# A change to a kernel

A Trainium2 kernel in raw Bass. Each change is traced through the code before it is run; then its result is given, and at the end why.

## The inputs

From the reference program:

~~~python
D_MODEL = 1024
BATCH = 1
SEQ = 256
DEPTH = 2
GRID_W = 64
CTX_LEN = 256
N_EVEN = (DEPTH + 1) // 2
N_ODD = DEPTH // 2
HEAD_DIM = 64
ATTN_HEADS = 8
KV_HEADS = 2
GQA_GROUP = ATTN_HEADS // KV_HEADS
WINDOW = 128
ATTN_BLOCK = 128
ROPE_BASE = 10000.0
GMLP_GROUPS = 8
GMLP_DIM = 64
CHUNK = 128
Q_W = ATTN_HEADS * HEAD_DIM
KV_W = KV_HEADS * HEAD_DIM
A_W = GMLP_GROUPS * GMLP_DIM
IN_W = Q_W + 2 * KV_W + 2 * A_W
MIX_W = Q_W + A_W
POOL_WINDOWS = (2, 4, 8, 16)
POOL_GROUPS = 4
POOL_DIM = D_MODEL // POOL_GROUPS
PEER_HEADS = 8
PEER_NKEYS = 128
PEER_EXPERTS = PEER_NKEYS * PEER_NKEYS
PEER_TOPK = 16
PEER_DKEY = 256
PEER_DHALF = PEER_DKEY // 2
PEER_BLOCK = 128
N_MOD = 6
EPS = 1e-6
DEPTH_2 = 1
NSA_HEADS = 8
NSA_KV_GROUPS = 2
NSA_HEADS_PER_GROUP = NSA_HEADS // NSA_KV_GROUPS
NSA_HEAD_DIM = 64
CMP_BLOCK = 32
CMP_STRIDE = 16
CMP_RATIO = CMP_BLOCK // CMP_STRIDE
CMP_HIDDEN = 256
SLC_BLOCK = 64
SLC_TOPK = 16
WINDOW_2 = 512
Q_BLOCK = 128
GLA_HEADS = 4
GLA_KEY_DIM = 64
def setup_inputs(seed=0):
    out = dict(first_inputs(seed))
    for name, value in second_inputs(seed + 1).items():
        if name != "x":
            out[name + "_2"] = value
    return out
def setup_inputs(seed=0):
    import zlib
    import numpy as np
    out = dict(_drawn_inputs(seed))
    spreads = {}
    factors = {'attn_sink': 8.0,
     'gmlp_b_s': 3.473,
     'pool_scale': 3.291,
     'cmp_pos_k_2': 64.0,
     'cmp_b1_k_2': 64.0,
     'cmp_b2_k_2': 64.0,
     'cmp_pos_v_2': 31.231,
     'cmp_b1_v_2': 28.04,
     'cmp_b2_v_2': 28.212,
     'gla_norm_g_2': 7.335,
     'b_grp_2': 28.96,
     'b_exp_2': 14.339,
     'g_final_2': 8.439,
     'cmp_w1_k_2': 3.696,
     'cmp_w2_k_2': 3.507,
     'g_ffn_2': 4.641}
    for name, (base, spread) in spreads.items():
        noise = np.random.default_rng([zlib.crc32(name.encode()), seed]).standard_normal(out[name].shape)
        drawn = base * np.exp(spread * noise) if base else spread * noise
        out[name] = __import__('jax').numpy.asarray(drawn.astype(out[name].dtype))
    for name, factor in factors.items():
        out[name] = (out[name] * factor).astype(out[name].dtype)
    return out
~~~

## The kernel

This version passes the check below. Parts that the changes do not touch are left out, as marked.

~~~python
from contextlib import ExitStack
import concourse.bass as bass
import numpy as np
from concourse import mybir
F32 = mybir.dt.float32
U32 = mybir.dt.uint32
I32 = mybir.dt.int32
ALU = mybir.AluOpType
ACT = mybir.ActivationFunctionType
AX = mybir.AxisListType.X
P = 128
T = 256
NT = T // P
D = 1024
KT = D // P
# ... lines 16 to 18 left out
RING = 4
# ... lines 20 to 22 left out
HEAD = 16
# ... lines 24 to 37 left out
COL_AT, COL_W = offsets([
    ("c", 8), ("cctx", 8), ("b_a", 2), ("bs", 8), ("posk", 16), ("posv", 16), ("wsT", 1024), ("keysT", 512),
    ("w2k", 128), ("w2v", 128), ("wr", 288), ("wa2", 256)])
ROW_AT, ROW_W = offsets([
# ... lines 42 to 48 left out
FIRST = (0, 2, 1, 3)
# ... lines 50 to 63 left out
    return sum(NT if name in TILED else 1 for name in earlier) + (t if tag in TILED else 0) + 1
def query_no(l, s):
    return 9 * l + s + 2
def normed(tag, n):
    return NT * NORMS.index(tag) + n
def turned(tag, n):
    return 4 * TURNS.index(tag) + n
# ... lines 71 to 85 stand in the diff
    return GROUPS * l + (n - GSLOTS) // PER + 1
# ... lines 87 to 89 left out
def shape_constants():
# ... lines 91 to 108 left out
    row, col = (t // 64).astype(np.float32), (t % 64).astype(np.float32)
# ... lines 110 to 138 left out
def program(nc, a, out):
    ctx = ExitStack()
    with ctx:
# ... lines 142 to 147 left out
        S = Sems()
        const = sb("const", [P, CONST_W])
        cols = sb("cols", [P, COL_W])
        rows = sb("rows", [P, ROW_W])
# ... lines 152 to 155 left out
        hT = sb("hT", [P, KT, T])
# ... lines 157 to 159 left out
        arena = sb("arena", [P, ARENA])
        bank = [ctx.enter_context(nc.psum_tensor(f"bank{i}", [P, 512], F32)) for i in range(8)]
# ... lines 162 to 186 left out
        ones = cst("ones")
        band = cst("band").rearrange("p (k g t) -> p k g t", k=NT, g=4)
        wsT = col("wsT").rearrange("p (g q) -> p g q", g=8)
        keysT = col("keysT").rearrange("p (l s n) -> p l s n", l=2, s=2)
        wr = col("wr").rearrange("p (k n) -> p k n", k=KT)
        cv = Carve(0)
# ... lines 193 to 200 stand in the diff
        qk = m1(NT, 640)
# ... lines 202 to 210 left out
        tmp1 = m1(NT * 320)
# ... lines 212 to 222 stand in the diff
        G_arena = pe_(4, 2 * D)
# ... lines 224 to 228 left out
        qb = pe_(4, 4, P)
        gx = qb.rearrange("p a b c -> p (a b c)")[:, 0:D].rearrange("p (a b) -> p a b", a=2)
        s16 = [pe_(16, P), gvec[:, :, :].rearrange("p a b -> p (a b)").rearrange("p (a b) -> p a b", b=P)]
# ... lines 232 to 251 left out
        def dealt(name, c, k=KT):
            chunks = DEALT[name]
            at = k * sum(n for _, n in chunks[:c])
            return a[name][:, at:at + k * chunks[c][1]].rearrange("p (k n) -> p k n", k=k)
        loads, slots, freed, wat = [], [], [], {}
        turn = list(range(RING))
        def enter(load, used, k=None):
            turn.append(turn.pop(0 if k is None else turn.index(k)))
            slots.append(turn[-1])
            loads.append(load)
            freed.append(used)
        def stream(tag, aps, used, places=None):
            wat[tag] = len(loads)
            for c, ap in enumerate(aps):
                enter(ap, used(c), places and places[c])
        lent = {}
        def lend(l):
# ... lines 269 to 271 left out
            for k in lent[l]:
                turn.remove(k)
        def regain(l, at):
            turn[at:at] = lent[l]
# ... lines 276 to 294 stand in the diff
        stream("w1k", [dealt("cmp_w1_k_2", 0, 16)], lambda c: ("hid", 1))
        stream("w1v", [dealt("cmp_w1_v_2", 0, 16)], lambda c: ("hid", 2))
        stream("in2_fill", [dealt("w_in_2", c) for c in Z_ORDER[3:8]], lambda i: ("pin2", 2 * i + 8))
        stream("nsa", [dealt("w_proj_nsa_2", 0, 4)], lambda c: ("branch", 4))
        stream("in2_last", [dealt("w_in_2", c) for c in Z_ORDER[8:10]], lambda i: ("pin2", 2 * i + 18))
# ... lines 300 to 309 stand in the diff
                if i >= first:
                    return wat[tag] + i - first
        def slot(i):
            _, k, n = loads[i].shape
            return ring[:, slots[i], 0:k * n].rearrange("p (k n) -> p k n", k=k)
        w_landed = [S[f"w_landed{i}"] for i in range(RING)]
        def wait_weight(eng, i):
            eng.wait_ge(w_landed[slots[i]], 16 * sum(loads[j] is not None and slots[j] == slots[i] for j in range(i + 1)))
# ... lines 318 to 402 left out
        def flat(ap):
            return ap.rearrange("p a b -> p (a b)")
        block = ctx.enter_context(nc.Block())
        @block.sync
        def _(sp):
# ... lines 408 to 417 stand in the diff
                sp.dma_start(gvec[:, i % 2, :], a["gains"][i:i + 1, :].to_broadcast([P, D])).then_inc(g_landed[i % 2], 16)
            def load_weight(i):
                earlier = [j for j in range(i) if slots[j] == slots[i]]
                if earlier:
                    sem, value = freed[earlier[-1]]
                    sp.wait_ge(S[sem], value)
                sp.dma_start(slot(i), loads[i]).then_inc(w_landed[slots[i]], 16)
            def load_weights(tag, n):
                for i in range(wat[tag], wat[tag] + n):
                    load_weight(i)
# ... lines 428 to 436 left out
            sp.dma_start(ctxn, a["ctx"].rearrange("(t p) d -> p t d", p=P)).then_inc(S["in_ctx"], 16)
            load_weight(wat["in1"])
            load_weight(wat["in1"] + 1)
# ... lines 440 to 484 stand in the diff
            load_weights("in2_fill", 5)
            load_weights("nsa", 1)
# ... lines 487 to 491 left out
            sp.wait_ge(S["x_mix"], NT * 3)
# ... lines 493 to 504 left out
        def _(pool):
            for l in range(2):
                for n in range(PICKS * NT):
# ... lines 508 to 512 left out
                    elif n % (2 * HEAD) == 0:
                        pool.wait_ge(S["idx_ready"], 9 * l + n // (2 * HEAD) + 2)
# ... lines 515 to 522 stand in the diff
                        out=gslot(l, n), out_offset=None, in_=a["experts"],
# ... lines 524 to 526 left out
        def _(act_):
# ... lines 528 to 549 left out
            def transposes_out(tag, dst=hT):
                for g in range(4):
# ... lines 552 to 565 stand in the diff
            root_table()
            def first_out(i):
                act_.wait_ge(S["modp"], i + 1)
                act_.activation(mparts[:, i], bank[i % 2][:, :], ACT.Copy).then_inc(S["modp_ev"], 1)
                act_.wait_ge(S["mod"], i + 1)
                c = FIRST[i]
                act_.activation(flat(mod)[:, 512 * c:512 * c + 512], bank[2 + i % 2][:, :], ACT.Copy).then_inc(S["mod_ev"], 1)
# ... lines 573 to 643 left out
            def peer(l):
                tag = f"t2_{l}"
                def enter(t):
                    act_.wait_ge(S["x_mix"], NT * l + t + 1)
                    tile_sum(x, h, t)
                    tile_root(f"n2_{l}", t)
                def turned_out(g):
                    act_.wait_ge(S["turned"], turned(tag, g + 1))
                    act_.activation(hT[:, 4 * (g % 2):4 * (g % 2) + 4, P * (g // 2):P * (g // 2) + P],
                                    bank[g][:, :].rearrange("p (k t) -> p k t", k=4), ACT.Copy).then_inc(S["turned_ev"], 1)
                def query_out(s):
                    act_.wait_ge(S["pq"], query_no(l, s))
                    act_.activation(flat(qb[:, s % 4]), bank[4 + s % 2][:, :], ACT.Copy).then_inc(S["pq_ev"], 1)
                def head_out(hh):
                    act_.wait_ge(S["pq"], 9 * l + hh + 1)
# ... lines 659 to 668 stand in the diff
                def gate_out(m, head=1):
# ... lines 670 to 672 left out
                    act_.activation(part, part, ACT.Exp).then_inc(S["gate_exp"], 1)
# ... lines 674 to 687 stand in the diff
                    act_.wait_ge(S["down_used"], GROUPS * l + j + 1)
# ... lines 689 to 699 left out
                for j in range(GROUPS):
# ... lines 701 to 704 left out
                    if j - 3 in QUERIED:
                        score_out(QUERIED[j - 3])
                    if j == 4:
# ... lines 708 to 718 stand in the diff
                    if l == 0 and (g, i) == (13, 0):
# ... lines 720 to 878 left out
        def _(v):
            link = Chain(v, S["dve_chain"])
            def bc(ap, axis, n):
                ap = ap.unsqueeze(axis)
                shape = list(ap.shape)
                shape[axis] = n
                return ap.to_broadcast(shape)
# ... lines 886 to 906 left out
            def add_tile(t, banks, gain, tag, done):
                for c in range(2):
                    v.wait_ge(S[tag], 2 * t + c + 1)
                    part = x[:, t, 512 * c:512 * c + 512]
                    link(v.tensor_tensor(gt[:, c], bank[banks[c]][:, :], gain[:, 512 * c:512 * c + 512], ALU.mult))
                    ins = v.tensor_tensor(part, part, gt[:, c], ALU.add)
                    if c:
                        ins.then_inc(S[done], 1)
                    else:
                        link(ins)
# ... lines 917 to 951 left out
                v.tensor_copy(both[:, :, k:k + 1], cols[:, 8 * k:8 * k + 8].rearrange("p (a b) -> p a b", b=1)).then_inc(S["cB"], 1)
            v.tensor_copy(cwin[:, :, 31:32], cols[:, 0:8].rearrange("p (a b) -> p a b", b=1)).then_inc(S["cB"], 1)
# ... lines 954 to 960 left out
            for half in range(2):
                v.wait_ge(S["mod_ev"], 2 * half + 2)
                scale = by_half(mod[:, 1], half)
# ... lines 964 to 1064 left out
            def out1(it):
# ... lines 1066 to 1072 left out
                v.tensor_tensor(heads[:, 2 * (it % 2):2 * (it % 2) + 2],
                                bank[6][:, 256 * (it % 2):256 * (it % 2) + 256].rearrange("p (a j d) -> p a j d", a=2, j=2),
                                bc(by_pair_out(ast[:, 5]), 3, 64), ALU.mult).then_inc(S["attn_o"], 1)
            softmax1(0)
            softmax1(1)
# ... lines 1078 to 1091 stand in the diff
            gain_into(mod[:, 4], "norm2_0").then_inc(S["gain_used"], 1)
            v.wait_ge(S["gain_used"], 2)
            def peer(l):
                def start(t):
                    v.wait_ge(S["x_mix"], NT * l + t + 1)
                    tile_mean(f"n2_{l}", t)
# ... lines 1098 to 1111 stand in the diff
                        for hh in range(h0, h1):
                            ins = v.tensor_tensor(cand[:, hh].rearrange("p (a b) -> p a b", a=16),
# ... lines 1114 to 1148 left out
                def down(g):
                    t, hh = g // 8, g % 8
                    for k in range(HEAD):
                        row = gslot(l, HEAD * g + k)[:, 0:D]
# ... lines 1153 to 1171 left out
                            gates(g // 2 + 1)
# ... lines 1173 to 1188 stand in the diff
                        tile_mean("n1_1", 0)
                    if l == 0 and g == 14:
                        v.wait_ge(S["mod_ev"], 16 + 6)
                        gain_into(mod[:, 1], "norm1_1").then_inc(S["gain_used"], 1)
                        pool_scale = wait_gain(v, "pool")
                        v.tensor_tensor(mod[:, 2], mod[:, 2], pool_scale, ALU.mult).then_inc(S["gain_used"], 1)
# ... lines 1195 to 1215 left out
            norm("nmix", x, h, g)
# ... lines 1217 to 1223 stand in the diff
                link(v.tensor_scalar(ang[:, i], cst("inv"), posf[:, i:i + 1], None, ALU.mult))
# ... lines 1225 to 1271 left out
            for t in range(NT):
                link(rope2(qr[:, t, 0:512], z[:, t, Z_Q:Z_Q + 512], rtmp[:, 0:256], 4, t))
# ... lines 1274 to 1279 stand in the diff
            b2k = rows[0:64, ROW_AT["b2k"][0]:ROW_AT["b2k"][0] + 64]
            b2v = rows[0:64, ROW_AT["b2v"][0]:ROW_AT["b2v"][0] + 64]
# ... lines 1282 to 1387 left out
            for i, n in enumerate(HALVES):
                b_first, b_later = halves(flat_b, n)
                first, later = halves(decays[i], n)
# ... lines 1391 to 1405 left out
            for i, n in enumerate(HALVES):
                v.wait_ge(S["lev_exp"], i + 1)
                first, later = halves(decays[i], n)
# ... lines 1409 to 1572 left out
        def _(pe):
            def bc(ap, axis, n):
                ap = ap.unsqueeze(axis)
                shape = list(ap.shape)
                shape[axis] = n
                return ap.to_broadcast(shape)
            def accumulate(dst, pairs):
                for i, (lhsT, rhs) in enumerate(pairs):
                    ins = pe.matmul(dst, lhsT, rhs, start=i == 0, stop=i == len(pairs) - 1)
                return ins
            def tile(ap, t):
                return ap[:, P * t:P * t + P]
# ... lines 1585 to 1587 left out
            def transposes(tag, src, ready, per=1):
                for g in range(4):
# ... lines 1590 to 1594 left out
                    for q in range(4):
# ... lines 1596 to 1609 stand in the diff
                    c, t = k // 2, k % 2
                    if k % 2 == 0:
                        wait_weight(pe, first + c)
# ... lines 1613 to 1615 left out
                    accumulate(bank[4 + k % 4][:, 0:widths[c]], [(tile(hT[:, i], t), w[:, i]) for i in range(KT)]).then_inc(
                        S[tag], 1)
            def quartered(dst, column, w):
                for k in range(2):
                    for j in range(4):
# ... lines 1621 to 1639 stand in the diff
                wait_weight(pe, wat["mod0"] + i)
                if i >= 2:
                    pe.wait_ge(S["modp_ev"], i - 1)
                quartered(bank[i % 2], lambda q: both[:, q], slot(wat["mod0"] + i)).then_inc(S["modp"], 1)
            def first_total(i):
                pe.wait_ge(S["modp_ev"], i + 1)
                if i >= 2:
                    pe.wait_ge(S["mod_ev"], i - 1)
                row = 32 * FIRST[i]
# ... lines 1649 to 1651 left out
            def context_total(i):
# ... lines 1653 to 1656 left out
                row = 32 * FIRST[i]
# ... lines 1658 to 1666 left out
            def in_tiles(*tiles):
                for k in tiles:
                    i, n = wat["in1"] + k // 2, INC[k // 2][1]
                    if k % 2 == 0:
                        wait_weight(pe, i)
                    if k == 3:
                        pe.wait_ge(S["pin1_ev"], 1)
                    elif k == 4:
                        pe.wait_ge(S["a_s_ev"], 4)
                    elif k > 4:
                        pe.wait_ge(S["pin1_ev"], k)
                    accumulate(bank[IN_BANK[k]][:, 0:n], [(tile(hT[:, q], k % 2), slot(i)[:, q]) for q in range(KT)]).then_inc(
# ... lines 1679 to 1690 stand in the diff
            first_part(0)
            pe.wait_ge(S["in_modb"], 64)
# ... lines 1693 to 1701 left out
            pe.wait_ge(S["turned_ev"], turned("t1_0", 4))
            in_tiles(0)
# ... lines 1704 to 1709 stand in the diff
            pe.wait_ge(S["rope1"], 2)
# ... lines 1711 to 1715 left out
            pe.wait_ge(S["turned_ev"], turned("tctx", 4))
# ... lines 1717 to 1724 stand in the diff
                pe.transpose(tile(bank[2], t), qk[:, t, 512:640], ident)
# ... lines 1726 to 1753 left out
            def value1(k):
# ... lines 1755 to 1762 left out
                accumulate(bank[6][:, at:at + 64], [(pT[:, k % 2, b], vals[b]) for b in range(4)]).then_inc(S["a_pv"], 1)
# ... lines 1764 to 1770 stand in the diff
                turn1(4 * it)
                if it < 3:
                    scores1(it + 1, 3)
                for p in range(4):
# ... lines 1775 to 1790 stand in the diff
                gmlp_mix(t)
            pe.wait_ge(S["rows_made"], 1)
            pe.wait_ge(S["a_s_ev"], 16)
            pe.wait_ge(S["pin1_ev"], 8)
            for r in range(8):
                if r >= 4:
                    pe.wait_ge(S["mod_ev"], 8 + r - 3)
                pe.matmul(bank[r % 4][:, :], rows_of(r), mrows, start=True, stop=True).then_inc(S["mod"], 1)
            pe.wait_ge(S["mod_ev"], 16)
# ... lines 1800 to 1806 stand in the diff
                    ins = pe.matmul(bank[4 + k // 2][:, 256 * (k % 2):256 * (k % 2) + 256], tile(h[:, t], k), band[:, t, k // 2],
                                    start=t == 0 and k % 2 == 0, stop=t == NT - 1, skip_group_check=True)
                    if t == NT - 1:
                        ins.then_inc(S["operands"], 1)
            def peer(l):
                tag, ready = f"t2_{l}", f"n2_{l}"
                def turn(t):
                    pe.wait_ge(S["normed"], normed(ready, t + 1))
                    for half in range(2):
                        g = 2 * t + half
                        for q in range(4):
# ... lines 1818 to 1836 stand in the diff
                        ins = pe.matmul(tile(bank[6 + s % 2], k), qb[:, s % 4, k], keysT[:, l, k % 2], start=True, stop=True)
                    ins.then_inc(S["ps"], 1)
                def first_query(hh):
                    i = wat[f"wq{l}"]
                    if hh == 0:
                        wait_weight(pe, i)
                        pe.wait_ge(S["turned_ev"], turned(tag, 2))
                    for k in range(2):
                        ins = accumulate(tile(bank[4 + hh], k),
# ... lines 1846 to 1869 stand in the diff
                    if l == 0 and (g, i) == (BLOCKS - 1, 0):
                        pe.wait_ge(S["mod_ev"], 16 + 10)
# ... lines 1872 to 1874 left out
                    for k in range(PER):
                        row = gslot(l, PER * j + k)[:, D:2 * D]
# ... lines 1877 to 1883 left out
                    if j in QUARTERS:
                        quarter(*QUARTERS[j])
                    if (g, i) == (SHADOW, 7):
# ... lines 1887 to 1899 stand in the diff
            pool_bands(1)
            wait_weight(pe, wat["pool"])
# ... lines 1902 to 2101 left out
            for t in range(NT):
                pe.wait_ge(S["AT"], 2 + 2 * len(HALVES))
                for q in range(2):
                    for c in (2 * t, 2 * t + 1):
                        if c:
                            pe.matmul(bank[t][:, 256 * q:256 * q + 256], QZ[:, q, c], st[:, c, q], start=c in (1, 2), stop=False,
                                      skip_group_check=True)
# ... lines 2109 to 2137 left out
            with pe.If(crowded == 0):
# ... lines 2139 to 2153 left out
                def combine(i):
                    pe.wait_ge(S["ysb_made"], 2 * (i + 1))
                    pe.wait_ge(S["selT_made"], i + 1)
                    for t in range(NT):
                        for c in range(2):
                            ins = pe.matmul(bank[4 + 2 * t + c][:, :], selT[:, t], ysb[:, c], start=i == 0, stop=i == PAIRS - 1,
                                            skip_group_check=True)
# ... lines 2161 to 2213 left out
_ROWS = {"sink": "attn_sink", "glag": "gla_norm_g_2", "b1k": "cmp_b1_k_2", "b1v": "cmp_b1_v_2", "b2k": "cmp_b2_k_2",
# ... lines 2215 to 2235 left out
    cols = np.concatenate([part[n] for n in COL_AT], 1)
    row = {n: f[_ROWS[n]].reshape(-1) for n in _ROWS}
    row["brt"] = np.concatenate([f["b_grp_2"][0], f["b_exp_2"][0]])
    rows = np.concatenate([row[n] for n in ROW_AT])[None]
# ... lines 2240 to 2266 left out
~~~

## The check

Each version is built for the chip and then run in the instruction-level simulator with its race detector on. The run must end, and the outputs must be finite and agree with the reference within bounds. A version can fail by a data race, a semaphore race, a deadlock, NaN or inf, wrong values, a read of memory that it has not written, or a refusal by the build. The simulator fills memory that was never written with NaN and refuses most reads of bytes that still belong to an earlier tile. The race detector takes semaphore waits and drains, with what follows from them, as order. Queue order serves between TensorE's matmuls and transposes, except in the row-tile case below; on another engine it does not order a compute instruction's write after an earlier compute instruction's read, whatever the distance. It also counts as data races, when nothing orders them, two engines on one PSUM bank and 32-partition quadrant, reads included; two matmuls from different row tiles of one tiling mode into one bank and quadrant; and two Pool instructions in which different Q7 cores both read or both write the same 16 partitions, the cores being counted from each operand's start partition. A wait on an engine's compute instruction covers its earlier compute instructions. Most reads of SBUF or PSUM bytes last written under another tensor's name are refused, padding included.

## Change 1, to the kernel above

~~~diff
--- before.py
+++ after.py
@@ -71,15 +71,14 @@
 OPERANDS = {"tq1": 2, "pctx": 2, "tk1": 1, "ppool": 8, "tkc": 2, "th1": 1, "tq2": 4, "tnsa": 2, "tgla": 3, "tkd": 2, "tgo": 2}
 SHADOW = 4
 STEPS = 15
-HIDDEN = [range(10), range(10, 12)]
-EARLY = 3
-QUARTERS = {3 * (i // 2) + i % 2: (2 + (EARLY + i) // 4, (EARLY + i) % 4) for i in range(24 - EARLY)}
+ROWS = 16
+LATE = [{SHADOW: 8, SHADOW + 1: 9}, {SHADOW: 10, SHADOW + 1: 11}]
+TOTALS = [{SHADOW + 1 + c: c for c in range(10)}, {SHADOW + 3: 10, SHADOW + 4: 11}]
+QUERY = [(0, 0), (1, 0), (0, 1), (1, 1), (2, 0), (3, 0), (2, 1), (3, 1)]
+QUARTERS = {3 * (i // 2) + i % 2: (3 + i // 4, i % 4) for i in range(20)}
 QUERIED = {j: s for j, (s, k) in QUARTERS.items() if k == 3}
 def selections(l, m, head=1):
     return 9 * l + (m + 1 if m else head) + 1
-def hidden(l, g):
-    c = HIDDEN[l].start + g - SHADOW
-    return [c] if c in HIDDEN[l] else []
 PER = 2
 GROUPS = PICKS * NT // PER
 def slot_free(l, n):
@@ -193,8 +192,7 @@
         mod = cv(6, D)
         m1 = Carve(cv.at)
         hflat = hT.rearrange("p a b -> p (a b)")
-        cB = hflat[:, 0:256].rearrange("p (a b) -> p a b", a=KT)
-        mpart = hflat[:, 512:1536].rearrange("p (a b) -> p a b", a=2)
+        cwin2 = hflat[:, 0:504].rearrange("p (k n) -> p k n", k=KT)
         proj = m1(NT, 1792)
         mixcat = m1(NT, D)
         mparts = mixcat.rearrange("p a (b n) -> p (a b) n", b=2)
@@ -212,11 +210,11 @@
         gst = m1(5, NT * 8)
         asts = [m1(6, 4) for _ in range(2)]
         modb = arena[:, ARENA - 512:ARENA]
-        modb1 = hflat[:, 1536:2048]
         assert m1.at <= ARENA - 512
         own = cst("band")
         cwin = own[:, 0:504].rearrange("p (k n) -> p k n", k=KT)
         mbias, mrows = own[:, 512:1024], own[:, 1024:1536]
+        mrows1, mrows2 = rows[:, 8:520], rows[:, 556:1068]
         both = own[:, 1536:1792].rearrange("p (k n) -> p k n", k=KT)
         pat = cst("pat")
         pe_ = Carve(cv.at)
@@ -276,19 +274,25 @@
         stream("mod0", [dealt("mod_w_0", c) for c in FIRST], lambda i: ("modp", i + 1))
         stream("in1", [dealt("attn_in_w", c) for c in range(4)],
                lambda c: (("pin1", 2), ("operands", operand("pctx", 2)), ("pin1", 6), ("pin1", 8))[c])
-        stream("mod0_rest", [dealt("mod_w_0", c) for c in range(4, 12)], lambda i: ("modp", 4 + i + 1), (0, 1, 0, 1, 0, 2, 1, 3))
-        stream("out1", [dealt("attn_out_w", c) for c in range(2)], lambda c: ("pout1", 3 + c), (0, 2))
-        stream("wq0", [dealt("peer_w_q_0", c) for c in range(3)], lambda c: ("pq", query_no(0, 2 * c + 1)), (1, 3, 0))
+        def mod_row(r):
+            return dealt("mod_w_0", 4 + r) if r < 8 else dealt("mod_w_1", r - 8)
+        def query_used(l):
+            return lambda c: ("pq", query_no(l, QUERY.index((c, 1))))
+        stream("rows", [mod_row(r) for r in range(15)], lambda r: ("modp", 4 + r + 1), (0, 0, 1, 0, 1, 0, 2, 1, 0, 2, 1, 0, 3, 2, 1))
+        stream("out1", [dealt("attn_out_w", c) for c in range(2)], lambda c: ("pout1", 3 + c), (0, 3))
+        stream("wq0", [dealt("peer_w_q_0", 0)], query_used(0), (2,))
+        stream("row_last", [mod_row(15)], lambda r: ("modp", 4 + 15 + 1), (1,))
+        stream("wq0_more", [dealt("peer_w_q_0", c) for c in (1, 2)], lambda i: query_used(0)(i + 1), (1, 0))
+        turn[:] = [3, 2, 1, 0]
         lend(0)
-        stream("wq0_last", [dealt("peer_w_q_0", c) for c in range(3, 4)], lambda c: ("pq", query_no(0, 7)))
-        stream("mod1", [dealt("mod_w_1", c) for c in range(10)], lambda c: ("modp", 12 + c + 1))
-        regain(0, 2)
+        stream("wq0_last", [dealt("peer_w_q_0", 3)], lambda c: query_used(0)(3))
+        stream("late0", [mod_row(8 + c) for c in (8, 9)], lambda i: ("modp", 12 + 8 + i + 1))
+        regain(0, 0)
         stream("pool", [dealt("pool_w", 0)], lambda c: ("py_pool", 4))
-        stream("wq1", [dealt("peer_w_q_1", c) for c in range(3)], lambda c: ("pq", query_no(1, 2 * c + 1)))
+        stream("wq1", [dealt("peer_w_q_1", c) for c in range(3)], query_used(1))
         lend(1)
-        stream("wq1_last", [dealt("peer_w_q_1", c) for c in range(3, 4)], lambda c: ("pq", query_no(1, 7)))
-        stream("mod1_rest", [dealt("mod_w_1", c) for c in range(10, 12)],
-               lambda c: ("modp", 12 + 10 + c + 1))
+        stream("wq1_last", [dealt("peer_w_q_1", 3)], lambda c: query_used(1)(3))
+        stream("late1", [mod_row(8 + c) for c in (10, 11)], lambda i: ("modp", 12 + 10 + i + 1))
         stream("in2", [dealt("w_in_2", c) for c in Z_ORDER[0:2]], lambda i: ("pin2", 2 * i + 2))
         regain(1, 0)
         stream("in2_third", [dealt("w_in_2", c) for c in Z_ORDER[2:3]], lambda i: ("pin2", 2 * i + 6))
@@ -300,10 +304,11 @@
         stream("gla", [dealt("w_proj_gla_2", 0, 4)], lambda c: ("branch", 8))
         stream("out2", [dealt("w_out_2", c) for c in range(2)], lambda c: ("pout2", 2 * c + 2))
         def query_load(l, c):
-            return wat[f"wq{l}"] + c if c < 3 else wat[f"wq{l}_last"]
-        def mod_load(c):
-            first = ("mod1", 0) if c < 10 else ("mod1_rest", 10)
-            return wat[first[0]] + c - first[1]
+            if c == 3:
+                return wat[f"wq{l}_last"]
+            return wat["wq0_more"] + c - 1 if l == 0 and c else wat[f"wq{l}"] + c
+        def row_load(r):
+            return wat["rows"] + r if r < 15 else wat["row_last"]
         def z_load(c):
             i = Z_ORDER.index(c)
             for tag, first in (("in2_last", 8), ("in2_fill", 3), ("in2_third", 2), ("in2", 0)):
@@ -408,10 +413,6 @@
             def load_mod_bias():
                 for c in range(4):
                     sp.dma_start(modb[32 * c:32 * c + 1], a["mod_b"][0:1, 512 * c:512 * c + 512]).then_inc(S["in_modb"], 16)
-            def load_mod1_bias(g):
-                for j in range(4):
-                    c = 4 * g + j
-                    sp.dma_start(modb1[32 * j:32 * j + 1], a["mod_b"][1:2, 512 * c:512 * c + 512]).then_inc(S["in_modb"], 16)
             def load_gain(i):
                 if i >= 2:
                     sp.wait_ge(S["gain_used"], i - 1)
@@ -440,45 +441,38 @@
             band_at = CONST_AT["band"][0]
             sp.dma_start(const[:, 288:band_at], a["const"][:, 288:band_at]).then_inc(S["in_const"], 16)
             sp.wait_ge(S["cB"], 1)
-            sp.dma_start(mbias[0:8], a["mod_b"][0, 2048:6144].rearrange("(r n) -> r n", r=8)).then_inc(S["in_pos"], 16)
+            sp.dma_start(mbias[0:8], a["mod_b"][0, 2048:6144].rearrange("(r n) -> r n", r=8)).then_inc(S["in_mbias"], 16)
+            sp.dma_start(mbias[8:20], a["mod_b"][1, :].rearrange("(r n) -> r n", r=12)).then_inc(S["in_mbias"], 16)
             load_weight(wat["in1"] + 2)
             load_weight(wat["in1"] + 3)
             sp.dma_start(cols[:, 16:COL_W], a["cols"][:, 16:COL_W]).then_inc(S["in_cols"], 16)
-            sp.dma_start(rows[:, :], a["rows"].to_broadcast([P, ROW_W])).then_inc(S["in_rows"], 16)
+            sp.dma_start(rows[:, 0:8], a["rows"][:, 0:8].to_broadcast([P, 8])).then_inc(S["in_rows"], 16)
             sp.dma_start(posi[:, :], a["pos3"]).then_inc(S["in_pos"], 16)
             load_gain(1)
-            load_weights("mod0_rest", 8)
+            load_weights("rows", 15)
             load_weights("out1", 2)
-            load_weights("wq0", 2)
-            sp.wait_ge(S["mod"], 16)
+            load_weights("wq0", 1)
+            load_weights("row_last", 1)
+            load_weights("wq0_more", 2)
+            sp.wait_ge(S["rows_made"], 2)
             sp.dma_start(const[:, band_at:CONST_W], a["const"][:, band_at:CONST_W]).then_inc(S["in_const"], 16)
-            load_weight(wat["wq0"] + 2)
             load_weights("wq0_last", 1)
-            sp.wait_ge(S["pq"], query_no(0, 7))
-            load_mod1_bias(0)
-            load_weights("mod1", 6)
-            sp.wait_ge(S["mod"], 16 + 4)
-            load_mod1_bias(1)
-            for c in range(6, 10):
-                load_weight(mod_load(c))
+            load_weights("late0", 2)
             sp.wait_ge(S["idx_ready"], 9)
             load_gain(2)
             load_gain(3)
-            sp.wait_ge(S["mod"], 16 + 8)
-            load_mod1_bias(2)
             load_gain(4)
             sp.wait_ge(S["up_used"], GROUPS)
             load_weights("pool", 1)
             load_weights("wq1", 3)
             load_weights("wq1_last", 1)
-            sp.wait_ge(S["pq"], query_no(1, 7))
-            load_mod1_bias(2)
-            load_weights("mod1_rest", 2)
+            load_weights("late1", 2)
             sp.wait_ge(S["idx_ready"], 18)
             load_gain(5)
             load_gain(6)
             sp.wait_ge(S["up_used"], 2 * GROUPS)
             load_weights("in2", 2)
+            sp.dma_start(rows[:, 8:ROW_W], a["rows"][:, 8:ROW_W].to_broadcast([P, ROW_W - 8])).then_inc(S["in_rows"], 16)
             load_weights("in2_third", 1)
             load_weights("w1k", 1)
             load_weights("w1v", 1)
@@ -515,8 +509,10 @@
                     if n >= GSLOTS:
                         if n % PER == 0:
                             pool.wait_ge(S["up_used"], slot_free(l, n))
+                    elif n == 4 and l == 0:
+                        pool.wait_ge(S["pout1"], 4)
                     elif n == 6:
-                        pool.wait_ge(S["pq"], query_no(l, 1))
+                        pool.wait_ge(S["pq"], query_no(l, QUERY.index((0, 1))))
                     elif l and n == 0:
                         pool.wait_ge(S["up_used"], GROUPS * l)
                     pool.indirect_dma_start(
@@ -552,14 +548,9 @@
                     act_.wait_ge(S["turned"], turned(tag, g + 1))
                     act_.activation(dst[:, 4 * (g % 2):4 * (g % 2) + 4, P * (g // 2):P * (g // 2) + P],
                                     bank[g][:, :].rearrange("p (k t) -> p k t", k=4), ACT.Copy).then_inc(S["turned_ev"], 1)
-            def mod_part_out(n):
-                act_.wait_ge(S["modp"], 12 + n + 1)
-                if n >= 2:
-                    act_.wait_ge(S["mod"], 16 + n - 1)
-                act_.activation(mpart[:, n % 2], bank[4 + n % 2][:, :], ACT.Copy, scale=1.0 / 32).then_inc(S["modp_ev"], 1)
             def mod_total_out(n):
                 act_.wait_ge(S["mod"], 16 + n + 1)
-                act_.activation(flat(mod)[:, 512 * n:512 * n + 512], bank[6 + n % 2][:, :], ACT.Copy).then_inc(S["mod_ev"], 1)
+                act_.activation(flat(mod)[:, 512 * n:512 * n + 512], bank[6][:, :], ACT.Copy).then_inc(S["mod_ev"], 1)
             act_.wait_ge(S["in_c"], 16)
             act_.activation(cols[:, 0:16], cols[:, 0:16], ACT.Silu).then_inc(S["silu_c"], 1)
             act_.wait_ge(S["in_ident"], 16)
@@ -659,10 +650,11 @@
                     act_.activation(flat(qb[:, 0])[:, 256 * hh:256 * hh + 256], bank[4 + hh][:, 0:256], ACT.Copy).then_inc(
                         S["pq_ev"], 1)
                     act_.wait_ge(S["ps"], 9 * l + hh + 1)
-                    act_.activation(s16[0][:, 2 * hh:2 * hh + 2, :], bank[6 + hh][:, 0:256].rearrange("p (a b) -> p a b", a=2),
+                    act_.activation(s16[0][:, 2 * hh:2 * hh + 2, :],
+                                    bank[6][:, 256 * hh:256 * hh + 256].rearrange("p (a b) -> p a b", a=2),
                                     ACT.Copy).then_inc(S["ps_ev"], 1)
                 def score_out(s):
-                    c, t = s // 2, s % 2
+                    c, t = QUERY[s]
                     act_.wait_ge(S["ps"], query_no(l, s))
                     act_.activation(s16[t][:, 4 * c:4 * c + 4, :], bank[6 + s % 2][:, :].rearrange("p (a b) -> p a b", a=4),
                                     ACT.Copy).then_inc(S["ps_ev"], 1)
@@ -674,14 +666,19 @@
                 enter(0)
                 turned_out(0)
                 turned_out(1)
-                enter(1)
+                if l:
+                    enter(1)
                 head_out(0)
                 head_out(1)
-                turned_out(2)
-                turned_out(3)
                 gate_out(0, 0)
                 query_out(1)
                 score_out(1)
+                if l == 0:
+                    enter(1)
+                turned_out(2)
+                turned_out(3)
+                query_out(2)
+                score_out(2)
                 def weigh(j):
                     t, at = PER * j // PICKS, PER * j % PICKS
                     part = act[:, t, at:at + PER]
@@ -708,11 +705,8 @@
                         gate_out(0)
                     if j == 10 or (j % HEAD == 8 and HEAD < j < 7 * HEAD):
                         gate_out(j // HEAD + 1)
-                    for c in hidden(l, g - 1):
-                        if i == 1:
-                            mod_part_out(c)
-                        if i == 5:
-                            mod_total_out(c)
+                    if i == 5 and g in TOTALS[l]:
+                        mod_total_out(TOTALS[l][g])
                     if l == 0 and (g, i) == (11, 0):
                         act_.wait_ge(S["x_peer"], 1)
                         tile_sum(x, h, 0)
@@ -1078,14 +1072,14 @@
             out1(0)
             softmax1(2)
             out1(1)
+            v.wait_ge(S["in_mbias"], 32)
+            v.wait_ge(S["modp"], 12)
+            v.tensor_tensor(mrows, bank[7][:, :], mbias, ALU.add).then_inc(S["rows_made"], 1)
             softmax1(3)
             gmlp_sums()
             out1(2)
             gmlp_scaled()
             out1(3)
-            v.wait_ge(S["in_pos"], 32)
-            v.wait_ge(S["modp"], 12)
-            v.tensor_tensor(mrows, bank[7][:, :], mbias, ALU.add).then_inc(S["rows_made"], 1)
             gmlp_out()
             v.wait_ge(S["attn_o"], 4)
             v.wait_ge(S["mod_ev"], 16)
@@ -1098,14 +1092,15 @@
                     tile_norm(f"n2_{l}", t, x, h, mod[:, 4], mod[:, 3])
                 add_tile(0, (4, 5) if l == 0 else (0, 1), mod[:, 2], ("pout1", "py_pool")[l], "x_mix")
                 start(0)
-                add_tile(1, (6, 7) if l == 0 else (2, 3), mod[:, 2], ("pout1", "py_pool")[l], "x_mix")
-                start(1)
+                if l:
+                    add_tile(1, (2, 3), mod[:, 2], "py_pool", "x_mix")
+                    start(1)
                 def top_k(m, step, h0=0, h1=2):
                     t, c = m // 4, m % 4
                     sides, picks = range(2 * h0, 2 * h1), slice(16 * h0, 16 * h1)
                     heads = h1 - h0
                     if step == 0:
-                        v.wait_ge(S["ps_ev"], query_no(l, 2 * c + t) if h1 == 2 else 9 * l + 1)
+                        v.wait_ge(S["ps_ev"], query_no(l, QUERY.index((c, t))) if h1 == 2 else 9 * l + 1)
                     if step < 5:
                         top16(step, lambda r: v16[:, r // 2, r % 2], lambda r: i16[:, r], lambda r: s16[t][:, 4 * c + r], sides)
                     elif step == 5:
@@ -1173,16 +1168,27 @@
                 def add_experts(t):
                     v.wait_ge(S["up_used"], GROUPS * l + GROUPS // NT * (t + 1))
                     v.wait_ge(S["pq_ev"], query_no(l, 7))
+                    if l:
+                        v.wait_ge(S["mod_ev"], 16 + 12)
                     for c in range(2):
                         link(v.tensor_tensor(gx[:, c], bank[2 * t + c][:, :], mod[:, 5, 512 * c:512 * c + 512], ALU.mult))
                     v.tensor_tensor(x[:, t], x[:, t], flat(gx), ALU.add).then_inc(S["x_peer"], 1)
                 for step in range(STEPS):
                     top_k(0, step, 0, 1)
+                if l == 0:
+                    v.wait_ge(S["modp"], 4 + ROWS)
+                    v.tensor_tensor(mrows1, bank[7][:, :], mbias, ALU.add).then_inc(S["rows_made"], 1)
+                    add_tile(1, (2, 3), mod[:, 2], "pout1", "x_mix")
+                    start(1)
                 for g in range(BLOCKS):
                     down(g)
                     if g == SHADOW - 1:
                         v.wait_ge(S["pq"], query_no(l, 7))
-                        v.tensor_copy(cB, bc(cols[:, 0:8], 2, 32)).then_inc(S["cB"], 1)
+                        link(v.memset(cwin2, 0.0))
+                        v.tensor_copy(cwin2[:, :, 31:32], cols[:, 0:8].rearrange("p (a b) -> p a b", b=1)).then_inc(S["cB"], 1)
+                    if g == SHADOW + 2:
+                        v.wait_ge(S["modp"], 4 + 18 + 2 * l)
+                        v.tensor_tensor(mrows2, mrows1, bank[7][:, :], ALU.add).then_inc(S["rows_made"], 1)
                     if g == 9:
                         add_experts(0)
                     if l == 0 and g == 12:
@@ -1217,7 +1223,7 @@
             v.wait_ge(S["normed"], normed("nmix", NT))
             v.tensor_copy(stat[:, 8:9], stat[:, 6:7]).then_inc(S["gain_used"], 1)
             posf = stat[:, 12:15]
-            v.wait_ge(S["in_pos"], 32)
+            v.wait_ge(S["in_pos"], 16)
             link(v.tensor_copy(posf, posi[:, :]))
             ang = tang[:, 0:3]
             for i in range(3):
@@ -1274,6 +1280,7 @@
                 link(rope2(qr[:, t, 512:640], z[:, t, Z_KS:Z_KS + 128], rtmp[:, 256:320], 1, t))
                 rope2(qr[:, t, 640:768], z[:, t, Z_KW:Z_KW + 128], rtmp[:, 320:384], 1, t).then_inc(S["rope2"], 1)
             v.wait_ge(S["hid"], 2)
+            v.wait_ge(S["in_rows"], 32)
             b1 = rows[0:64, ROW_AT["b1k"][0]:ROW_AT["b1k"][0] + 512]
             v.tensor_tensor(flat(H1)[0:64], bank[3][0:64, :], b1, ALU.add).then_inc(S["cmp_v"], 1)
             v.wait_ge(S["cmp"], 2)
@@ -1596,14 +1603,12 @@
                         k = 4 * half + q
                         ins = pe.transpose(bank[g][:, P * q:P * q + P], src[:, t, P * k:P * k + P], ident)
                     ins.then_inc(S["turned"], 1)
-            def project_out1():
-                for t in range(NT):
-                    pe.wait_ge(S["turned_ev"], turned("tcat", 2 * t + 2))
-                    for c in range(2):
-                        i = wat["out1"] + c
-                        wait_weight(pe, i)
-                        accumulate(bank[4 + 2 * t + c][:, :], [(tile(hT[:, q], t), slot(i)[:, q]) for q in range(KT)]).then_inc(
-                            S["pout1"], 1)
+            def project_out1(t, c):
+                pe.wait_ge(S["turned_ev"], turned("tcat", 2 * t + 2))
+                i = wat["out1"] + c
+                wait_weight(pe, i)
+                accumulate(bank[(4, 2)[t] + c][:, :], [(tile(hT[:, q], t), slot(i)[:, q]) for q in range(KT)]).then_inc(
+                    S["pout1"], 1)
             def project(tag, first, widths, ready):
                 pe.wait_ge(S["turned_ev"], turned(ready, 4))
                 for k in range(2 * len(widths)):
@@ -1621,19 +1626,19 @@
                         ins = pe.matmul(dst[32 * j:32 * j + 32, :], column(2 * j + k), w[:, 2 * j + k],
                                         start=k == 0, stop=k == 1, skip_group_check=True)
                 return ins
-            def mod_parts(n):
-                wait_weight(pe, mod_load(n))
-                if n >= 2:
-                    pe.wait_ge(S["modp_ev"], 4 + n - 1)
-                quartered(bank[4 + n % 2], lambda q: cB[:, q], slot(mod_load(n))).then_inc(S["modp"], 1)
+            def late_row(l, c):
+                i, r = wat[f"late{l}"] + c % 2, 8 + c
+                wait_weight(pe, i)
+                for k in range(2):
+                    for j in range(4):
+                        ins = pe.matmul(bank[7][32 * j:32 * j + 32, :], cwin2[:, 2 * j + k, 31 - r:63 - r], slot(i)[:, 2 * j + k],
+                                        start=c % 2 == 0 and k == 0, stop=c % 2 == 1 and k == 1, skip_group_check=True)
+                ins.then_inc(S["modp"], 1)
             def mod_total(n):
-                pe.wait_ge(S["modp_ev"], 4 + n + 1)
-                if n >= 2:
-                    pe.wait_ge(S["mod_ev"], 16 + n - 1)
-                row = 32 * (n % 4)
-                pe.matmul(bank[6 + n % 2][:, :], ones, mpart[:, n % 2], start=True, stop=False)
-                pe.matmul(bank[6 + n % 2][:, :], ones[row:row + 1], modb1[row:row + 1], start=False, stop=True).then_inc(
-                    S["mod"], 1)
+                pe.wait_ge(S["rows_made"], 2 if n < 8 else 3 if n < 10 else 4)
+                if n:
+                    pe.wait_ge(S["mod_ev"], 16 + n)
+                pe.matmul(bank[6][:, :], rows_of(8 + n), mrows1 if n < 8 else mrows2, start=True, stop=True).then_inc(S["mod"], 1)
             def rows_of(r):
                 return pat[:, r:r + 1].to_broadcast([P, P])
             def first_part(i):
@@ -1679,12 +1684,14 @@
                         S["pin1"], 1)
             def row_parts(*rows):
                 for r in rows:
-                    i = wat["mod0_rest"] + r
+                    i = row_load(r)
+                    if r == 8:
+                        pe.wait_ge(S["rows_made"], 1)
                     wait_weight(pe, i)
                     for k in range(2):
                         for j in range(4):
                             ins = pe.matmul(bank[7][32 * j:32 * j + 32, :], cwin[:, 2 * j + k, 31 - r:63 - r], slot(i)[:, 2 * j + k],
-                                            start=r == 0 and k == 0, stop=r == 7 and k == 1, skip_group_check=True)
+                                            start=r == 0 and k == 0, stop=r in (7, ROWS - 1) and k == 1, skip_group_check=True)
                     ins.then_inc(S["modp"], 1)
             pe.wait_ge(S["in_ident"], 16)
             pe.wait_ge(S["cB"], 3)
@@ -1704,6 +1711,8 @@
             for i in range(4):
                 context_total(i)
             in_tiles(1, 2, 3)
+            pe.wait_ge(S["cB"], 4)
+            row_parts(0)
             pe.wait_ge(S["mod_ev"], 8)
             pe.wait_ge(S["modp_ev"], 4)
             transposes("tctx", ctxn, "nctx")
@@ -1717,8 +1726,7 @@
             for t in range(NT):
                 accumulate(bank[t][:, 0:256], [(tile(hcT[:, i], t), slot(wat["in1"] + 1)[:, i, 0:256]) for i in range(KT)]).then_inc(
                     S["operands"], 1)
-            pe.wait_ge(S["cB"], 4)
-            row_parts(0)
+            row_parts(1)
             pe.wait_ge(S["rope1"], 4)
             pe.wait_ge(S["operands_ev"], operand("pctx", NT))
             for t in range(NT):
@@ -1764,7 +1772,8 @@
             pe.wait_ge(S["operands_ev"], operand("tk1", 1))
             scores1(0, 0, 1, 2, 3)
             in_tiles(4)
-            row_parts(1)
+            row_parts(2, 3)
+            between = {(1, 1): 6, (1, 3): 7, (2, 1): 10, (2, 3): 11, (3, 1): 13, (3, 3): 14}
             for it in range(4):
                 if it < 3:
                     scores1(it + 1, 0, 1, 2)
@@ -1775,16 +1784,18 @@
                     if p < 3:
                         turn1(4 * it + p + 1)
                     value1(4 * it + p)
-                    if it == 3 and p < 3:
-                        row_parts(5 + p)
+                    if (it, p) in between:
+                        row_parts(between[it, p])
                 if it == 0:
                     in_tiles(5)
-                    row_parts(2)
+                    row_parts(4, 5)
                 elif it == 1:
-                    in_tiles(6, 7)
-                    row_parts(3)
+                    in_tiles(6)
+                    row_parts(8)
+                    in_tiles(7)
+                    row_parts(9)
                 elif it == 2:
-                    row_parts(4)
+                    row_parts(12)
             pe.wait_ge(S["in_cols"], 16)
             pe.wait_ge(S["a_pt_ev"], 16)
             for t in range(NT):
@@ -1800,7 +1811,9 @@
             pe.wait_ge(S["mixed"], NT)
             transposes("tcat", mixcat, "attn_o", per=2)
             pe.wait_ge(S["attn_o"], 4)
-            project_out1()
+            project_out1(0, 0)
+            project_out1(0, 1)
+            project_out1(1, 0)
             def pool_bands(t):
                 pe.wait_ge(S["normed"], normed("n1_1", t + 1))
                 for k in range(8):
@@ -1818,19 +1831,20 @@
                             ins = pe.transpose(tile(bank[g], q), tile(h[:, t], 4 * half + q), ident)
                         ins.then_inc(S["turned"], 1)
                 def quarter(s, k):
-                    c, t = s // 2, s % 2
+                    c, t = QUERY[s]
                     i = query_load(l, c)
                     if k == 0:
                         if t == 0:
                             wait_weight(pe, i)
-                        if c == 0:
-                            pe.wait_ge(S["turned_ev"], turned(tag, 2 * t + 2))
+                        else:
+                            pe.wait_ge(S["turned_ev"], turned(tag, 4))
                         pe.wait_ge(S["pq_ev"], query_no(l, max(s - 2, 0)))
                     ins = accumulate(tile(bank[4 + s % 2], k), [(tile(slot(i)[:, q], k), tile(hT[:, q], t)) for q in range(KT)])
                     if k == 3:
                         ins.then_inc(S["pq"], 1)
                 def scores(s):
-                    t = s % 2
+                    if l == 0 and s == 1:
+                        pe.wait_ge(S["rows_made"], 2)
                     pe.wait_ge(S["pq_ev"], query_no(l, s))
                     pe.wait_ge(S["ps_ev"], query_no(l, max(s - 2, 0)))
                     for k in range(4):
@@ -1846,24 +1860,26 @@
                                          [(tile(slot(i)[:, q], 2 * hh + k), tile(hT[:, q], 0)) for q in range(KT)])
                     ins.then_inc(S["pq"], 1)
                 def first_scores(hh):
-                    if l == 0:
-                        pe.wait_ge(S["x_mix"], NT)
                     pe.wait_ge(S["pq_ev"], 9 * l + hh + 1)
                     for k in range(2):
-                        ins = pe.matmul(tile(bank[6 + hh], k), qb[:, 0, 2 * hh + k], keysT[:, l, k], start=True, stop=True)
+                        ins = pe.matmul(tile(bank[6], 2 * hh + k), qb[:, 0, 2 * hh + k], keysT[:, l, k], start=True, stop=True)
                     ins.then_inc(S["ps"], 1)
                 turn(0)
                 first_query(0)
                 first_scores(0)
+                if l == 0:
+                    row_parts(15)
                 first_query(1)
                 first_scores(1)
+                if l == 0:
+                    project_out1(1, 1)
+                for k in range(4):
+                    quarter(1, k)
+                scores(1)
                 turn(1)
                 for k in range(4):
-                    quarter(1, k)
-                for k in range(EARLY):
                     quarter(2, k)
-                    if k == 0:
-                        scores(1)
+                scores(2)
                 for j in range(GROUPS):
                     g, i = j // 8, j % 8
                     t = g // 8
@@ -1887,13 +1903,10 @@
                         pe.wait_ge(S["cB"], 5 + l)
                         pe.wait_ge(S["pq_ev"], query_no(l, 7))
                         pe.wait_ge(S["ps_ev"], query_no(l, 7))
-                    if i == 7:
-                        for c in hidden(l, g):
-                            mod_parts(c)
-                    if i == 3:
-                        for c in hidden(l, g - 1):
-                            pe.wait_ge(S["in_modb"], 64 * (2 + c // 4 + l))
-                            mod_total(c)
+                    if i == 7 and g in LATE[l]:
+                        late_row(l, LATE[l][g])
+                    if i == 3 and g in TOTALS[l]:
+                        mod_total(TOTALS[l][g])
             peer(0)
             pe.wait_ge(S["x_peer"], 1)
             keep_warm(8, 0)
~~~

### Trace

1. Hunks in order.
 - Constants: `ROWS`, `LATE`, `TOTALS`, `QUERY`, `QUARTERS` of 20.
 - Views: `cwin2` in hT, `mrows1` and `mrows2` in `rows`.
 - Ring streams: "rows" (15), "row_last", "wq0_more", "late0", "late1", `turn[:] = [3, 2, 1, 0]`.
 - SP: `in_mbias`, split `rows` load, const band load behind `rows_made` 2.
 - Pool: n == 4 waits for `pout1`, n == 6 for the new query number.
 - ACT: one bank 6 for totals, head scores in halves of bank 6, later `enter(1)`.
 - DVE: mrows earlier, mrows1, delayed `add_tile(1)` on banks 2 and 3, mrows2, `in_pos` 16, `in_rows` 32.
 - PE: `project_out1(t, c)`, rows 0 to 15 in bank 7, `late_row`, `mod_total`.

2. Ring slots. mod0 and in1 take 0..3 each. Rows take 0,0,1,0,1,0,2,1,0,2,1,0,3,2,1.
 - Row 0 frees on `pin1` 2, row 1 on `modp` 5, row 2 on pctx. PE runs pctx and row 1 before row 2.
 - Row 6 (slot 2) needs `pin1` 6; tile 5 is issued at it 0 and row 6 at (1,1).
 - Row 12 (slot 3) needs `pin1` 8; `in_tiles(7)` is in it 1.
 - out1 takes slot 0 (after row 11) and slot 3 (after row 12), wq0 c0 slot 2 (after row 13), row 15 slot 1 (after row 14), wq c1 slot 1 (`modp` 20), wq c2 slot 0 (`pout1` 3).
 The PE order 0,0 / 0,1 / 1,0 makes `pout1` 3 the last use of out1 c0. No load waits on something behind itself.

3. Lending. The body of `lend` is left out. The pool waits match lending slots 3 and 2: n == 4 waits for `pout1` 4 (out1 c1, slot 3), n == 6 for query (0,1), the last use of wq0 c0 in slot 2. wq0_last then takes slot 1, late0 slots 0 and 1. `QUERY.index((0,1))` is 2, so `query_no` is 4: two head queries, s=1, s=2 give `pq` 4.

4. Does DVE deadlock at `v.wait_ge(S["modp"], 12)` before `softmax1(3)`? Row 7 is issued after `value1(7)`, which needs softmax 1, `out1(0)` and, through the scores for it 2 issued before it, the start of `softmax1(2)`; all of these stand before this wait on DVE. PE then waits for `rows_made` 1 at r == 8, after tile 6. DVE reaches that increment after out1(1), which needs value 7. No cycle.

5. Bank 7. Row 0 starts each quadrant at k == 0 and all later rows accumulate. DVE reads after row 7, and row 8 waits for `rows_made` 1. It reads again after row 15, and `scores(1)`, the next writer, waits for `rows_made` 2. Row 0 moved ahead of the context transposes (banks 0 to 3). Could IN_BANK[1..3] be bank 7? That table is left out; tile 3 waits for tile 0's evacuation, which fits three banks with 7 kept apart. Nothing printed shows a clash.

6. Values. Row r lands in partitions 32j + r through `31 - r:63 - r`. The highest r is 19: columns 12 to 43 of 63. Bias rows 8:20 match `rows_of(8 + n)`. mrows2 = mrows1 + bank 7, where bank 7 holds only the late pair: rows 16, 17 in layer 0 and 18, 19 in layer 1. Is `pat` wide enough for column 19? Its width is left out; the first const load boundary of 288 fits two 128-column tables and a 32-column one.

7. Counts. `modp`: 4 + 16 = 20, then 22 and 24, as `4 + 18 + 2 * l`. `rows_made`: 1, 2, 3, 4, as in `mod_total`. `cB`: 5 and 6. `mod_total(n)` waits for `mod_ev` 16 + n, so the single bank 6 is evacuated after each total of a layer; for n = 0 and n = 10, the first total of each layer, `ps_ev` of query 7 covers bank 6.

8. Bank 6 halves: does `first_scores(1)` write while ACT reads head 0's half? It waits for `pq_ev` 9l + 2, incremented by ACT after head 0's bank 6 read in ACT's stream. A wait on an engine's compute instruction covers its earlier compute instructions, so this is ordered. Each start clears bits only; the PSUM page of the Trainium skill says the data stay, and these matmuls do not accumulate.

9. hT and banks 2, 3. `turned_out(0)` and (1) write the first token half while `project_out1(1, 1)` reads the second. The (0, c) projections are covered by x_mix 1. `turn(1)` comes after (1,1) on PE and waits for normed 2, hence after `add_tile(1)` has read banks 2 and 3. ACT's `turned_out(2)` follows `turned`. tcat's evacuation of banks 2 and 3 is covered by `turned("tcat", 4)`.

10. Startup cycle? DVE: head 0 top-k, modp 20, mrows1, `add_tile(1)`. ACT: heads, gate 0, query 1, score 1, `enter(1)`. PE: first scores, row 15, head 1, (1,1), quarter 1, `scores(1)`. `scores(1)` needs mrows1, which needs row 15 only; `enter(1)` needs x_mix 2, which needs `pout1` 4. All run forward.

11. Query order. Quarter 1 uses bank 5 after `pq_ev` 2, quarter 2 bank 4 after turned 4. Quarters end at j = 28, and ACT's score at 31, before j = 39. m = 2 now comes from s = 4, done at j = 10 against 12 before; m = 3 at 16 against 24. DVE waits grow no longer.

12. `rows` memory. mrows1 (8:520) is written after only rows[:, 0:8] was loaded. DVE's read of mrows1 for mrows2 follows modp 22, and PE had waited for `rows_made` 2 before that, so write and read are ordered. Layer 1's mrows2 write waits for modp 24, after PE's reads. The final load of 8:ROW_W waits for `up_used` 2 * GROUPS, after `mod_total(11)`. `in_rows` 32 stands before b1. The column names suggest 8 + 512 + 36 + 512, so 1068 fits.

13. Band reload. `rows_made` 2 comes after modp 20, which covers PE's reads of cwin and mrows, and the instruction itself reads mbias. `in_pos` now has one load and the printed wait is 16.

14. mod. Layer 0 rewrites parts 0 to 4 after all norm2 reads. Part 5 is rewritten in layer 1 at g 7 and 8, after layer 0's `add_experts`; the new wait for `mod_ev` 28 comes after down(9), while PE needs down(8) only. cwin2 overwrites hT after query 7, with memset linked to the copy.

15. Gathers can now run during `add_tile(1)`. It touches x, mod, gt and PSUM. The place of gt is left out; this is the remaining arena risk.

16. No fault follows from the printed lines. The riskiest new access is bank 7 held across layer 0's peer start, closed by `pe.wait_ge(S["rows_made"], 2)` in `scores`. The forecast is a pass, with residual doubt on gt, `pat` and IN_BANK.

Verdict before the run: it passes the check (chance of passing: 77 in 100).

### Result

The version passed the check. It also gave the right result on a Trainium2 chip.

## Why change 1 passed

A near version failed with a data race:

~~~text
RaceCondition: Single-core race (core 0)
READ(arena) without proper synchronization with prior op WRITE(arena) which is Activation instruction #1214, but this READ is only synchronized with Activation instructions through #1203.
Prior Instruction I-4422 : ACT Activation wait:S[mod]>=27 out=[dt.float32@arena_set+5120:[[20480, 128], [1, 512]]] in=[dt.float32@bank6_set:[[512, 128], [1, 512]], 0, 1, 0] func=ActivationFunctionType.Copy  update:S[mod_ev]++1
[cut]
~~~

From that version to this one:

~~~diff
--- before.py
+++ after.py
@@ -74,5 +74,5 @@
 ROWS = 16
 LATE = [{SHADOW: 8, SHADOW + 1: 9}, {SHADOW: 10, SHADOW + 1: 11}]
-TOTALS = [{SHADOW + 1 + c: c for c in range(10)}, {9: 10, 10: 11}]
+TOTALS = [{SHADOW + 1 + c: c for c in range(10)}, {SHADOW + 3: 10, SHADOW + 4: 11}]
 QUERY = [(0, 0), (1, 0), (0, 1), (1, 1), (2, 0), (3, 0), (2, 1), (3, 1)]
 QUARTERS = {3 * (i // 2) + i % 2: (3 + i // 4, i % 4) for i in range(20)}
@@ -1169,4 +1169,6 @@
                     v.wait_ge(S["up_used"], GROUPS * l + GROUPS // NT * (t + 1))
                     v.wait_ge(S["pq_ev"], query_no(l, 7))
+                    if l:
+                        v.wait_ge(S["mod_ev"], 16 + 12)
                     for c in range(2):
                         link(v.tensor_tensor(gx[:, c], bank[2 * t + c][:, :], mod[:, 5, 512 * c:512 * c + 512], ALU.mult))
@@ -1185,5 +1187,5 @@
                         link(v.memset(cwin2, 0.0))
                         v.tensor_copy(cwin2[:, :, 31:32], cols[:, 0:8].rearrange("p (a b) -> p a b", b=1)).then_inc(S["cB"], 1)
-                    if g == SHADOW + 3:
+                    if g == SHADOW + 2:
                         v.wait_ge(S["modp"], 4 + 18 + 2 * l)
                         v.tensor_tensor(mrows2, mrows1, bank[7][:, :], ALU.add).then_inc(S["rows_made"], 1)
~~~

The weakest place is `mod[:, 5]` in layer 1. `mod_total_out` writes modulation chunks 10 and 11 there, at arena columns 5120 to 6143, and `add_experts(0)` reads them on the Vector engine after `down(9)`.

The near version issued those totals at g = 9 and 10. The message's prior instruction fits: `wait:S[mod]>=27` is 16 + 10 + 1, so n = 10, writing `arena_set+5120` from bank 6. The reader is not named. It is likely the `gx` multiply of `add_experts(0)`. Its `up_used` wait asks for the first half of the groups, j up to 63, while total 10 came at j = 75. Its `pq_ev` wait covers only ACT's work up to query 7.

This version adds `v.wait_ge(S["mod_ev"], 16 + 12)`, which covers both writes. The rule, from the message, is that a cross-engine read needs a semaphore path from the write. The architecture page of the Trainium skill likewise says the engines synchronize only through semaphores.

The earlier totals keep the wait from blocking: `TOTALS` puts them at g = 7 and 8, and `mrows2` is made at g = `SHADOW + 2` = 6, all before the wait at g = 9. With total 11 at g = 10, the new wait would likely hold DVE before `down(10)`, which total 11's groups need (not run).

The trace in hindsight. Step 14 decided it: it places the totals at g 7 and 8 and the `mod_ev` 28 wait after `down(9)`. Step 16 nevertheless ranks bank 7 as the riskiest access, while the near version broke at `mod[:, 5]`.

Step 11 leaves out one query in the group loop that comes later. For m = 6 the query was s = 5, ending at j = 18; it is now s = 6, ending at j = 22. Its claim "DVE waits grow no longer" is not refuted by this: the `gates(g // 2 + 1)` line suggests that DVE selects m = 6 only near g = 10, and DVE already waits for query 7 at g = 3. The queries for m = 2 (10 against 12), m = 3 (16 against 24), m = 5 (4 against 6) and m = 7 (28 against 30) come earlier.

Steps 5, 6, 12 and 15 rested in part on left-out lines: IN_BANK, the width of `pat`, the row widths and the place of `gt`. The pass settles these for the check, and the chip run gave the right result too.

To carry over. When producers are interleaved into a later loop of another engine, find the first block that reads each produced slice, check that a wait there covers the last producer, and check that every producer's block comes before that wait.
